# A change to a kernel

A Trainium2 kernel in Tile. Each change is traced through the code before it is run; then its result is given, and at the end why.

## The inputs

From the reference program:

~~~python
D_MODEL = 2048
BATCH = 1
SEQ = 256
DEPTH = 1
HEAD_DIM = 128
NSA_HEADS = 8
NSA_KV_HEADS = 2
CMP_LEN = 32
CMP_STRIDE = 16
CMP_HIDDEN = 2 * HEAD_DIM
SEL_BLOCK = 64
SEL_TOP_N = 16
NSA_WINDOW = 512
NSA_Q_CHUNK = 64
SWA_HEADS = 8
SWA_KV_HEADS = 2
SWA_WINDOW = 128
MOBA_HEADS = 8
MOBA_KV_HEADS = 2
MOBA_BLOCK = 256
MOBA_TOP_K = 3
MOBA_Q_CHUNK = 16
BAND_BLOCK = 128
N_BUCKETS = 32
BUCKET_MAX_DIST = 128
TOTAL_HEADS = NSA_HEADS + SWA_HEADS + MOBA_HEADS
N_BRANCHES = 3
MIX_WIDTH = NSA_HEADS * HEAD_DIM
D_FF = 4 * D_MODEL
RMS_EPS = 1e-6
NEG_INF = -1e30
FORCE_SCORE = 1e30
TINY = 1e-30
SPLIT_POINTS = tuple(int(v) for v in np.cumsum(SPLIT_SIZES)[:-1])
D_IN = sum(SPLIT_SIZES)
MEM_LEN = 256
EPS = 1e-6
POOL_WINDOWS = (2, 4, 8, 16)
POOL_GROUP_DIM = D_MODEL // 8
POOL_DIM = POOL_GROUP_DIM * len(POOL_WINDOWS)
HGRN_DK = 128
HGRN_DV = 128
HGRN_HEADS = D_MODEL // 256
HGRN_DIM = HGRN_HEADS * HGRN_DK
MIX_DIM = POOL_DIM + HGRN_DIM
IN_DIM = POOL_DIM + 4 * HGRN_DIM
def setup_inputs(seed=0):
    out = dict(first_inputs(seed))
    for name, value in second_inputs(seed + 1).items():
        if name != "x":
            out[name + "_2"] = value
    return out
def setup_inputs(seed=0):
    import zlib
    import numpy as np
    out = dict(_drawn_inputs(seed))
    spreads = {}
    factors = {'cmp_pos': 2.849,
     'swa_sinks': 8.0,
     'norm_mix': 7.232,
     'pool_scale_2': 3.863,
     'hgrn_norm_2': 8.0,
     'norm_xattn_2': 6.613,
     'norm_mem_2': 4.675,
     'norm_final_2': 7.973,
     'norm_mlp': 3.277,
     'norm_ffn_2': 8.0}
    for name, (base, spread) in spreads.items():
        noise = np.random.default_rng([zlib.crc32(name.encode()), seed]).standard_normal(out[name].shape)
        drawn = base * np.exp(spread * noise) if base else spread * noise
        out[name] = jnp.asarray(drawn.astype(out[name].dtype))
    for name, factor in factors.items():
        out[name] = (out[name] * factor).astype(out[name].dtype)
    return out
~~~

## The kernel

This version passes the check below. Parts that the changes do not touch are left out, as marked.

~~~python
import math
from contextlib import ExitStack
import numpy as np
import concourse.bass as bass
import concourse.tile as tile
from concourse import mybir
F32 = mybir.dt.float32
F32R = mybir.dt.float32r
I32 = mybir.dt.int32
U8 = mybir.dt.uint8
AF = mybir.ActivationFunctionType
ALU = mybir.AluOpType
AX = mybir.AxisListType
PSUM = bass.MemoryType.PSUM
DRAM = bass.MemoryType.DRAM
D = 2048
S = 256
P = 128
HD = 128
KK = 2
CB = 512
EPS = 1e-6
TINY = 1e-30
NEG = -1e30
N_LEVELS = 8
def _blocks(w, cols=None):
    w = np.asarray(w)
    k, n = w.shape
    w = w.reshape(k // (P * KK), KK, P, n // CB, CB)
    return np.ascontiguousarray(w.transpose(3, 0, 2, 1, 4))
def _col(v):
    v = np.asarray(v).reshape(-1)
    return np.ascontiguousarray(v.reshape(-1, P).T)
def _nat(x):
    return np.ascontiguousarray(np.asarray(x).reshape(2, P, -1).transpose(1, 0, 2))
def _trans(x):
    x = np.asarray(x).reshape(S, -1).T
    return np.ascontiguousarray(x.reshape(-1, P, S).transpose(1, 0, 2))
def _bucket(dist):
    n = np.maximum(dist, 0)
    ratio = np.log(np.maximum(n, 1).astype(np.float32) / np.float32(16)) / np.float32(math.log(8.0))
    large = np.minimum(16 + (ratio * np.float32(16)).astype(np.int32), 31)
    return np.where(n < 16, n, large)
# ... lines 44 to 73 left out
        same = (s[:, None] // (2 * w)) == (s[None, :] // (2 * w))
# ... lines 75 to 124 left out
        a["xw" + n] = _blocks(g["xattn_w" + n + "_2"][0])
    r = np.concatenate([g["router_group_2"][0], g["router_expert_2"][0]], axis=1)
    a["router"] = np.ascontiguousarray(r.reshape(16, P, 20).transpose(1, 0, 2))
    a["w_gate"] = np.stack([_blocks(g["w_gate_2"][0, e])[0] for e in range(16)])
    a["w_up"] = np.stack([_blocks(g["w_up_2"][0, e])[0] for e in range(16)])
    a["w_down"] = np.stack([_blocks(g["w_down_2"][0, e]) for e in range(16)])
    a.update(_constants())
    return a
class Operand:
    def __init__(self, alloc, kt, name, n=S):
        self.per = 1024 // n
        self.hi = [alloc([self.per, n], F32R, name + "h") for _ in range(kt // self.per)]
        self.lo = [alloc([self.per, n], F32R, name + "l") for _ in range(kt // self.per)]
    def at(self, k, ts):
        g, j = divmod(k, self.per)
        return self.hi[g][:, j, ts], self.lo[g][:, j, ts]
    def group(self, k0, n, ts):
        g, j = divmod(k0, self.per)
        return self.hi[g][:, j:j + n, ts], self.lo[g][:, j:j + n, ts]
def tile_model(ctx, tc, A, out, dbg=None, upto=99):
    nc = tc.nc
    sb = ctx.enter_context(tc.tile_pool(name="sb", bufs=1))
    ps = ctx.enter_context(tc.tile_pool(name="ps", bufs=1, space=PSUM))
    dr = ctx.enter_context(tc.tile_pool(name="dr", bufs=1, space=DRAM))
    V, SC, G, T = nc.vector, nc.scalar, nc.gpsimd, nc.tensor
    N_RAW, N_HI, N_LO, N_S4, N_S2 = 6, 4, 4, 29, 10
    N_GATHER = 4
    def s4(shape, dt=F32, name="s4"):
        return sb.tile([P] + shape, dt, tag="S4", bufs=N_S4, name=name)
    def s2(shape, dt=F32, name="s2"):
        assert int(np.prod(shape)) <= 512
        return sb.tile([P] + shape, dt, tag="S2", bufs=N_S2, name=name)
    def s1(shape, dt=F32, name="s1"):
        assert int(np.prod(shape)) <= 256
        return sb.tile([P] + shape, dt, tag="S1", bufs=4, name=name)
    def tiny(shape, dt=F32, name="tn", bufs=16):
        assert int(np.prod(shape)) <= 8
        return sb.tile([P] + shape, dt, tag="tiny", bufs=bufs, name=name)
    def keep(shape, name, dt=F32, p=P):
        return sb.tile([p] + shape, dt, tag="k_" + name, name=name)
    def const(name, eng=None, dt=F32):
        a = A[name]
        t = sb.tile(list(a.shape), dt, tag="k_" + name, name=name)
        (eng or nc.gpsimd).dma_start(t, a)
        return t
    def acc(name="acc"):
        return ps.tile([P, CB], F32, tag="acc", bufs=4, name=name)
    def misc(name="ms", dt=F32):
        return ps.tile([P, CB], dt, tag="ms", bufs=4, name=name)
    def bc(ap, n):
        return ap.unsqueeze(len(ap.shape)).to_broadcast(list(ap.shape) + [n])
    def row_all(name, off, n):
        a = A[name]
        return bass.AP(tensor=a.tensor, offset=a.offset + off, ap=[[0, P], [1, n]])
    def dump(name, ap):
        if dbg is not None and name in dbg:
            nc.sync.dma_start(dbg[name], ap)
    def wtile(src, shape, eng=None):
        raw = sb.tile([P] + shape, F32, tag="raw", bufs=N_RAW, name="raw")
        (eng or nc.sync).dma_start(raw, src)
        hi = sb.tile([P] + shape, F32R, tag="whi", bufs=N_HI, name="whi")
        SC.copy(hi, raw)
        lo = sb.tile([P] + shape, F32R, tag="wlo", bufs=N_LO, name="wlo")
        V.tensor_sub(lo, raw, hi.bitcast(F32))
        return hi, lo
    def mm3(o, x, wh, wl, first, last):
        xh, xl = x
        T.matmul(o, xh, wh, start=first, stop=False)
        T.matmul(o, xh, wl, start=False, stop=False)
        T.matmul(o, xl, wh, start=False, stop=last)
    TS = [slice(0, P), slice(P, 2 * P)]
    def dense_block(x, kt, src):
        p = [acc(), acc()]
        for kq in range(kt // KK):
            wh, wl = wtile(src[kq], [KK, CB])
            for k in range(KK):
                kk = kq * KK + k
                for t in range(2):
                    mm3(p[t], x.at(kk, TS[t]), wh[:, k], wl[:, k], kk == 0, kk == kt - 1)
        return p
    def split(dst, src, scale=None):
        h, l = dst
        if scale is None:
            SC.copy(h, src)
            V.tensor_sub(l, src, h.bitcast(F32))
        else:
            SC.mul(h, src, scale)
            V.scalar_tensor_tensor(l, src, scale, h.bitcast(F32), op0=ALU.mult, op1=ALU.subtract)
    def transposed(nat, n=4, mk=None):
        p = (mk or misc)("tp")
        for j in range(n):
            T.transpose(p[:, j * P:(j + 1) * P], nat[:, j * P:(j + 1) * P], ident)
        return p[:, :n * P].rearrange("p (j t) -> p j t", j=n)
    def operand(kt, name):
        return Operand(s4, kt, name)
    def norm_operand(dst, k0, t, nat, gain):
        p = transposed(nat)
        y = s2([4, P], name="gx")
        V.tensor_mul(y, p, bc(gain[:, k0:k0 + 4], P))
        split(dst.group(k0, 4, TS[t]), y)
    def sumsq(ss, t, j, src):
        sq = s2([CB], name="sq")
        SC.activation(sq, src, AF.Square, accum_out=ss[:, t, j:j + 1])
    def rstd_of(ss, n, name, m=2):
        v = keep([m], "rsv" + name)
        V.tensor_reduce(v, ss, op=ALU.add, axis=AX.X)
        return rstd_from(v, n, name, m)
    def rstd_from(v, n, name, m=2):
        r = keep([m], "rsr" + name)
        q = keep([m], "rsq" + name)
        V.tensor_scalar(v, v, 1.0 / n, EPS, op0=ALU.mult, op1=ALU.add)
        G.tensor_tensor(r, v, mhalf[:, 0:1].to_broadcast([P, m]), op=ALU.pow)
        V.tensor_mul(q, r, r)
        V.tensor_mul(q, q, v)
        V.tensor_scalar(q, q, -0.5, 1.5, op0=ALU.mult, op1=ALU.add)
        V.tensor_mul(r, r, q)
        return r
    def times(r, c, name):
        y = keep([r.shape[1]], name)
        V.tensor_scalar(y, r, c, None, op0=ALU.mult)
        return y
# ... lines 246 to 250 left out
    for c in range(4):
        cs = slice(4 * c, 4 * c + 4)
        xt = s4([4, S], name="xt")
        nc.sync.dma_start(xt, A["x_tr"][:, cs])
        V.tensor_mul(xt, xt, bc(gain1[:, cs], S))
        split(h1.group(4 * c, 4, slice(0, S)), xt)
    def gated(tiles, after):
        for tl in tiles:
            flat = tl.rearrange("p a b -> p (a b)") if len(tl.shape) == 3 else tl
            V.tensor_copy(flat[:, 0:1], after)
    def load_nat(name, eng, after=None):
        ts = []
        for nb in range(4):
            x = s4([2, CB], name="xn")
            if after is not None:
                gated([x], after)
            eng.dma_start(x, A[name][:, :, nb * CB:(nb + 1) * CB])
            ts.append(x)
        return ts
    def stats(tiles, name):
        ss = keep([2, 4], "ss" + name)
        for nb in range(4):
            for t in range(2):
                sumsq(ss, t, nb, tiles[nb][:, t])
        return rstd_of(ss, D, name)
    r1 = stats(load_nat("x_nat", nc.gpsimd), "n1")
    rq = times(r1, HD ** -0.5, "rq")
    rh = times(r1, 0.5, "rh")
    relb = const("rel_bias")
    oneh, mrow, brow = [s2([CB], name="b%d" % j) for j in range(3)]
    nc.gpsimd.dma_start(oneh[:32], A["c_onehot"])
    nc.gpsimd.dma_start(mrow[:24], A["c_maskrow"])
    pb = misc("pb")
    T.matmul(pb[:24, :], relb, oneh[:32], start=True, stop=True)
    V.tensor_add(brow[:24], pb[:24, :], mrow[:24])
    bdr = dr.tile([24, CB], F32, name="bdr")
    nc.gpsimd.dma_start(bdr, brow[:24])
    def bias_tile(h0, nh=4, j0=0, n=S, after=None):
        b = s4([nh, n], name="bias")
        if after is not None:
            gated([b], after)
        src = bass.AP(tensor=bdr.tensor, offset=bdr.offset + h0 * CB + 384 - j0 - n, ap=[[1, P], [CB, nh], [1, n]])
        nc.gpsimd.dma_start(b, src)
        return b
    def backward(b, h0, nh, c, n, step=1):
        base = b[:, h0, c:c + 1]
        return bass.AP(tensor=base.tensor, offset=base.offset,
                       ap=[list(base.ap[0]), [b.shape[2], nh], [-step, n]])
    def evac_nat(p, scale, mk=None):
        y = s2([CB], name="nat")
        SC.mul(y, p, scale)
        return y
    def block_T(p, dst, j0, scale):
        for t in range(2):
            tp = transposed(evac_nat(p[t], scale[:, t:t + 1]))
            V.tensor_copy(dst[:, j0:j0 + 4, TS[t]], tp)
    def evac_block(p, scale, name):
        y = s4([2, CB], name=name)
        for t in range(2):
            SC.mul(y[:, t], p[t], scale[:, t:t + 1])
        return y
    W = A["w_in"]
    akT = s4([4, S], name="akT")
    block_T(dense_block(h1, 16, W[0]), akT, 0, r1)
    def q_blocks(w, name):
        qs = []
        for j in range(2):
            q = s4([4, S], name=name)
            block_T(dense_block(h1, 16, w[j]), q, 0, rq)
            qs.append(q)
        return qs
    aqT = q_blocks(W[1:3], "aqT")
    acT = s4([4, S], name="acT")
    block_T(dense_block(h1, 16, W[3]), acT, 0, r1)
    av = evac_block(dense_block(h1, 16, W[4]), r1, "av")
    wag = s2([16, 24], name="wag")
    nc.gpsimd.dma_start(wag, A["w_agate"])
    wagh = s2([16, 24], F32R, name="wagh")
    wagl = s2([16, 24], F32R, name="wagl")
    split((wagh, wagl), wag)
    agate = keep([2, 24], "agate")
    for t in range(2):
        p = misc("pag")
        for k in range(16):
            mm3(p[:, :24], h1.at(k, TS[t]), wagh[:, k], wagl[:, k], k == 0, k == 15)
        SC.activation(agate[:, t], p[:, :24], AF.Tanh, scale=rh[:, t:t + 1])
    V.tensor_scalar(agate, agate, 0.5, 0.5, op0=ALU.mult, op1=ALU.add)
    posT = const("pos_tr")
    w2 = s2([2, 2, P], name="cmp_w2")
    nc.gpsimd.dma_start(w2, A["cmp_w2"])
    hm = const("c_headmask")
    cmask = const("c_cmpmask")
    kcm = keep([2, 15], "kcm")
    Vz = s4([8, P], name="Vz")
    for ty in range(2):
# ... lines 346 to 351 left out
        for half in range(2):
# ... lines 353 to 356 left out
            V.tensor_sub(s[:, :, 32:62], kp[:, ls], s[:, :, 0:30].bitcast(F32))
            st.append(s)
        pc = acc("pc")
        for lq in range(8):
# ... lines 361 to 373 left out
        V.scalar_tensor_tensor(z1[:30], z2[:30], 1.0, z0[:30], op0=ALU.add, op1=ALU.mult)
        pt = misc("pt")
        for k in range(2):
            T.transpose(pt[:, k * 32:k * 32 + 30], z1[:30, k * P:(k + 1) * P], ident[:30, :30])
        zT = s2([2, 30], name="zT")
        V.tensor_copy(zT, pt[:, 0:64].rearrange("p (k c) -> p k c", k=2)[:, :, :30])
        po = misc("po")
        if ty == 0:
            for k in range(2):
                T.matmul(po[:, :30], w2[:, 0, k], zT[:, k], start=k == 0, stop=k == 1)
            V.tensor_scalar(kcm.rearrange("p a b -> p (a b)"), po[:, :30], 0.5, None, op0=ALU.mult)
        else:
            ze = s2([2, 8, 16], name="ze")
            V.memset(ze, 0.0)
            for k in range(2):
                for kv in range(2):
                    src = zT[:, k, kv * 15:(kv + 1) * 15].unsqueeze(1).to_broadcast([P, 4, 15])
                    V.tensor_copy(ze[:, k, kv * 4:(kv + 1) * 4, 0:15], src)
            for k in range(2):
                T.matmul(po[:, :P], ze[:, k].rearrange("p a b -> p (a b)"), w2[:, 1, k], start=k == 0, stop=k == 1)
            V.tensor_mul(Vz, po[:, :P].unsqueeze(1).to_broadcast([P, 8, P]), bc(hm, P))
    def probs(qT, h0, kT, bias, t, gate=None, sink=None):
        nh = 4 if t == 0 else 2
        nk = P * (t + 1)
        Ps = []
        for b in range(4 // nh):
            hl = b * nh
            hh = h0 + hl
            sp = misc("sp")
            sv = sp.rearrange("p (h k) -> p h k", h=nh)
            for j in range(nh):
                T.matmul(sv[:, j], qT[:, hl + j, TS[t]], kT[:, :nk], start=True, stop=True)
            L = s2([nh, nk], name="L")
            V.tensor_add(L, sv, backward(bias, hl, nh, nk - 1, nk))
            nm = tiny([nh], name="nm")
            V.tensor_reduce(nm, L, op=ALU.max, axis=AX.X, negate=True)
            if sink is not None:
                V.tensor_tensor(nm, nm, sink[0][:, hh:hh + nh], op=ALU.min)
            sm = tiny([nh], name="sm")
            for j in range(nh):
                SC.activation(L[:, j], L[:, j], AF.Exp, bias=nm[:, j:j + 1], accum_out=sm[:, j:j + 1])
            if sink is not None:
                e = tiny([nh], name="es")
                V.tensor_add(e, sink[1][:, hh:hh + nh], nm)
                SC.activation(e, e, AF.Exp)
                V.tensor_add(sm, sm, e)
            V.tensor_scalar(sm, sm, TINY, None, op0=ALU.max)
            V.reciprocal(sm, sm)
            if gate is not None:
                V.tensor_mul(sm, sm, gate[:, hh:hh + nh])
            V.tensor_mul(L, L, bc(sm, nk))
            Ps.append(L)
        pt = s4([t + 1, CB], name="PT")
        for kb in range(t + 1):
            tp = misc("tp")
            for j in range(4):
                T.transpose(tp[:, j * P:(j + 1) * P], Ps[j // nh][:, j % nh, kb * P:(kb + 1) * P], ident)
            SC.copy(pt[:, kb], tp)
        return pt
    def pv(o, pt, v, t, first, last):
        for kb in range(t + 1):
            T.matmul(o, v[:, kb], pt[:, kb], start=first and kb == 0, stop=last and kb == t)
    def as4(p):
        return p.rearrange("p (j t) -> p j t", j=4)
    biases = [bias_tile(0), bias_tile(4)]
    bias_far = bias_tile(0, 8, S, P)
    bra = operand(8, "bra")
    ptc = s2([2, P], name="ptc")
    for t in range(2):
        sp = misc("spc")
        sv = sp[:, :P].rearrange("p (h c) -> p h c", h=8)
        for h in range(8):
            T.matmul(sv[:, h, :15], aqT[h // 4][:, h % 4, TS[t]], kcm[:, h // 4], start=True, stop=True)
        L = s2([8, 16], name="Lc")
        V.memset(L, 0.0)
        Lv = L[:, :, :15]
        c0, near = (96, 7) if t == 0 else (224, 15)
        for kv in range(2):
# ... lines 452 to 456 left out
        V.tensor_reduce(nm, Lv, op=ALU.max, axis=AX.X)
# ... lines 458 to 461 left out
        V.tensor_reduce(sm, Lv, op=ALU.add, axis=AX.X)
        V.tensor_scalar(sm, sm, TINY, None, op0=ALU.max)
        V.reciprocal(sm, sm)
        V.tensor_mul(sm, sm, agate[:, t, 0:24:3])
        V.tensor_mul(Lv, Lv, bc(sm, 15))
        tp = misc("tpc")
        T.transpose(tp[:, :P], L.rearrange("p a b -> p (a b)"), ident)
        V.tensor_copy(ptc[:, t], tp[:, :P])
    for kv in range(2):
        h0 = 4 * kv
        for t in range(2):
            psel = probs(aqT[kv], h0, akT[:, kv], biases[kv], t, gate=agate[:, t, 1:24:3])
            pwin = probs(aqT[kv], h0, akT[:, 2 + kv], biases[kv], t, gate=agate[:, t, 2:24:3])
            o = misc("o")
            pv(o, psel, av[:, :, kv * P:(kv + 1) * P], t, True, False)
            pv(o, pwin, av[:, :, 256 + kv * P:256 + (kv + 1) * P], t, False, False)
            for j in range(4):
                T.matmul(o[:, j * P:(j + 1) * P], Vz[:, h0 + j], ptc[:, t], start=False, stop=j == 3)
            split(bra.group(h0, 4, TS[t]), as4(o))
    if dbg and "bra" in dbg:
        dump_op(nc, dbg["bra"], bra)
    if upto <= 1:
        return
    snk = keep([8], "snk")
    nc.gpsimd.dma_start(snk, row_all("sinks", 0, 8))
    nsnk = keep([8], "nsnk")
    V.tensor_scalar(nsnk, snk, -1.0, None, op0=ALU.mult)
    def plain_branch(w, h_off, name, sink=None):
        p = dense_block(h1, 16, w[0])
        kT = s4([2, S], name=name + "kT")
        v = s4([2, S], name=name + "v")
        for t in range(2):
            y = s2([S], name="nat")
            SC.mul(y, p[t][:, :S], r1[:, t:t + 1])
            SC.mul(v[:, t], p[t][:, S:], r1[:, t:t + 1])
            V.tensor_copy(kT[:, :, TS[t]], transposed(y, 2))
        qT = q_blocks(w[1:3], name + "q")
        op = operand(8, name)
        for kv in range(2):
            bias = bias_tile(h_off + 4 * kv, after=qT[kv][:, 0, 0:1])
            for t in range(2):
                pp = probs(qT[kv], 4 * kv, kT[:, kv], bias, t, sink=sink)
                o = misc("o")
                pv(o, pp, v[:, :, kv * P:(kv + 1) * P], t, True, True)
                split(op.group(4 * kv, 4, TS[t]), as4(o))
        return op
    brb = plain_branch(W[5:8], 8, "brb", sink=(nsnk, snk))
    brc = plain_branch(W[8:11], 16, "brc")
    for n, op in (("brb", brb), ("brc", brc)):
        if dbg and n in dbg:
            dump_op(nc, dbg[n], op)
    if upto <= 2:
        return
    mixed = [s4([2, CB], name="mixed") for _ in range(4)]
    mixT = None
    for m, op in enumerate((bra, brb, brc)):
        if m == 2:
            mixT = operand(16, "mixT")
        for nb in range(4):
            pg = dense_block(h1, 16, W[11 + 4 * m + nb])
            gate = []
            for t in range(2):
                g = s2([CB], name="mg")
                SC.activation(g, pg[t], AF.Tanh, scale=rh[:, t:t + 1])
                gate.append(g)
            py = dense_block(op, 8, A["w_branch"][m, nb])
            for t in range(2):
# ... lines 529 to 533 left out
                if m == 2:
                    split(mixT.group(4 * nb, 4, TS[t]), transposed(mixed[nb][:, t]), 0.5)
    if dbg and "mixT" in dbg:
        dump_op(nc, dbg["mixT"], mixT)
    if upto <= 3:
        return
    gain2 = const("norm_mlp")
    x = load_nat("x_nat", nc.gpsimd, mixed[0][:, 0, 0:1])
    h2 = operand(16, "h2")
    def residual_block(nb, p, ss, h, gain):
        for t in range(2):
            V.tensor_add(x[nb][:, t], x[nb][:, t], p[t])
            finish_block(nb, t, ss, h, gain)
    def finish_block(nb, t, ss, h, gain):
        sumsq(ss, t, nb, x[nb][:, t])
        norm_operand(h, 4 * nb, t, x[nb][:, t], gain)
    def dump_x(name):
        if dbg and name in dbg:
            for nb in range(4):
                nc.sync.dma_start(dbg[name][:, :, nb * CB:(nb + 1) * CB], x[nb])
    ss2 = keep([2, 4], "ss2")
    for nb in range(4):
# ... lines 556 to 560 left out
    def mlp_in(c):
        hid = operand(16, "hid")
        for nb in range(4):
            p = dense_block(h2, 16, A["w_mlp_in"][4 * c + nb])
            for t in range(2):
                y = s2([CB], name="hn")
                SC.activation(y, p[t], AF.Relu, scale=r2[:, t:t + 1])
                V.tensor_mul(y, y, y)
                split(hid.group(4 * nb, 4, TS[t]), transposed(y))
        return hid
    gain3 = const("norm_mix_2")
# ... lines 572 to 574 left out
    for c in range(4):
        if c < 3:
            hids.append(mlp_in(c + 1))
        if c == 3:
            h3 = operand(16, "h3")
        for nb in range(4):
            if c == 3:
                gf = s2([CB], name="gf")
                gated([gf], hids[3].hi[nb].bitcast(F32)[:, 0, 0:1])
                nc.gpsimd.dma_start(gf, row_all("norm_final_row", nb * CB, CB))
            p = dense_block(hids[c], 16, A["w_mlp_out"][c, nb])
            for t in range(2):
                xt = x[nb][:, t]
                V.tensor_add(xt, xt, p[t])
                if c == 3:
                    sumsq(ssa, t, nb, xt)
                    V.tensor_mul(xt, xt, gf)
                    sumsq(ssb, t, nb, xt)
                    norm_operand(h3, 4 * nb, t, xt, gain3)
    ra = rstd_of(ssa, D, "na")
    vb = keep([2], "vb")
    V.tensor_reduce(vb, ssb, op=ALU.add, axis=AX.X)
# ... lines 597 to 603 left out
    W = A["w_in_2"]
# ... lines 605 to 609 left out
    for dst, k0 in ((lev, 0), (lev8, 8)):
        n = dst.shape[1]
        raw = s4([n, P], name="levraw")
        gated([raw], rab[:, 0:1])
        nc.gpsimd.dma_start(raw, A["c_levels"][:, k0:k0 + n])
        SC.copy(dst, raw)
    lmask = keep([N_LEVELS, P], "lmask", U8)
    lmf = s4([N_LEVELS, P], name="lmf")
    gated([lmf], rab[:, 0:1])
    nc.gpsimd.dma_start(lmf, A["c_levelmask"])
    V.tensor_copy(lmask, lmf)
    hgn = keep([P], "hgn")
    nc.gpsimd.dma_start(hgn, row_all("hgrn_norm_2", 0, P))
    mixT2 = operand(16, "mixT2")
    def hgrn_half(hb):
        l0, d, lm = [s2([CB], name="lb%d" % j) for j in range(3)]
        gated([l0, d], rab[:, 0:1])
        nc.gpsimd.dma_start(l0, row_all("hgrn_lb", hb * CB, CB))
        nc.gpsimd.dma_start(d, row_all("hgrn_lb", 1024 + hb * CB, CB))
        V.tensor_sub(d, d, l0)
        V.scalar_tensor_tensor(l0, d, -1.0, d, op0=ALU.mult, op1=ALU.max)
        SC.activation(l0, l0, AF.Exp, scale=-1.0)
        SC.activation(l0, l0, AF.Ln, bias=one)
        V.scalar_tensor_tensor(l0, d, 0.0, l0, op0=ALU.max, op1=ALU.add)
        V.tensor_sub(lm, d, l0)
        def b2(ap):
            return ap.unsqueeze(1).to_broadcast([P, 2, CB])
# ... lines 637 to 642 left out
        V.scalar_tensor_tensor(a, f, 0.0, a, op0=ALU.min, op1=ALU.subtract)
# ... lines 644 to 650 left out
        V.scalar_tensor_tensor(a, a, 0.0, b, op0=ALU.max, op1=ALU.add)
        V.tensor_sub(a, a, b2(l0))
        lf = (s4([2, CB], F32R, name="lfh"), s4([2, CB], F32R, name="lfl"))
        split(lf, a)
        def silu2(p, name):
            y = s4([2, CB], name=name)
            for t in range(2):
                th = s2([CB], name="th")
                SC.activation(th, p[t], AF.Tanh, scale=rab_h[:, t:t + 1])
                SC.mul(y[:, t], p[t], rab[:, t:t + 1])
                V.scalar_tensor_tensor(y[:, t], th, 1.0, y[:, t], op0=ALU.add, op1=ALU.mult)
            return y
# ... lines 663 to 673 left out
        for h in range(4):
# ... lines 675 to 678 left out
            for t in range(2):
                E = s4([8, P], name="E")
                for half in range(2):
                    pl = misc("pl")
                    lv = lev8 if t == 1 and half == 0 else lev[:, 4 * half:4 * half + 4]
                    T.matmul(pl, lf[0][:, t, hd], lv, start=True, stop=False)
# ... lines 685 to 688 left out
                for l in range(1, N_LEVELS):
# ... lines 690 to 692 left out
                    V.tensor_mul(ev[:, :, 1], ev[:, :, 1], qv[:, :, 1])
                E0.append(E)
                for half in range(2):
                    sp = misc("hs")
                    for j in range(4):
                        l = 4 * half + j
                        lhs, rhs = (kt, qt) if l == 0 else (E[:, l], E[:, l])
                        T.matmul(sp[:, j * P:(j + 1) * P], lhs, rhs, start=True, stop=True)
                    for j in range(4):
                        V.copy_predicated(sc[:, t], lmask[:, 4 * half + j], sp[:, j * P:(j + 1) * P])
            sp = misc("ho")
            T.matmul(sp[:, :P], E0[0][:, 0], E0[1][:, 0], start=True, stop=True)
            V.tensor_copy(sc[:, 2], sp[:, :P])
            po = misc("o")
            T.matmul(po[:, 0:P], sc[:, 0], v[:, 0, hd], start=True, stop=True)
            T.matmul(po[:, P:2 * P], sc[:, 1], v[:, 1, hd], start=True, stop=False)
# ... lines 709 to 711 left out
        for t in range(2):
# ... lines 713 to 718 left out
            V.tensor_mul(o2[t], o2[t], bc(r, P))
            split(mixT2.group(8 + 4 * hb, 4, TS[t]), transposed(o2[t].rearrange("p a b -> p (a b)")), 0.5)
    for hb in range(2):
        hgrn_half(hb)
    u = [evac_block(dense_block(h3, 16, W[8 + j]), rab, "u") for j in range(2)]
    pws = keep([8], "pws")
    nc.gpsimd.dma_start(pws, A["pool_scale_2"])
    for g in range(4):
        band = s2([2, S], name="band")
        pw = s2([2, S], name="pw")
        gated([band, pw], u[g // 2][:, 0, 0:1])
        nc.gpsimd.dma_start(band, A["c_band"][:, :, g])
        nc.gpsimd.dma_start(pw, A["pool_w"][:, g])
        pp = misc("pp")
        for c in range(2):
            cc = 2 * (g % 2) + c
# ... lines 735 to 738 left out
        V.tensor_copy(pT.rearrange("p a b -> p (a b)"), pp)
        po = misc("po")
        for dd in range(2):
            for c in range(2):
                T.matmul(po[:, dd * S:(dd + 1) * S], pw[:, c, dd * P:(dd + 1) * P], pT[:, c], start=c == 0, stop=c == 1)
        for dd in range(2):
            k = 2 * g + dd
            h, l = mixT2.at(k, slice(0, S))
            split((h, l), po[:, dd * S:(dd + 1) * S], pws[:, k:k + 1])
    if dbg and "mixT2" in dbg:
        dump_op(nc, dbg["mixT2"], mixT2)
# ... lines 750 to 754 left out
    for nb in range(4):
# ... lines 756 to 766 left out
    for c in range(4):
        mt, mn = s4([4, S], name="mt"), s4([2, CB], name="mn")
        gated([mt, mn], mixT2.lo[3].bitcast(F32)[:, 0, 0:1])
        nc.gpsimd.dma_start(mn, A["mem_nat"][:, :, c * CB:(c + 1) * CB])
        nc.gpsimd.dma_start(mt, A["mem_tr"][:, 4 * c:4 * c + 4])
        V.tensor_mul(mt, mt, bc(gm[:, 4 * c:4 * c + 4], S))
        split(memh.group(4 * c, 4, slice(0, S)), mt)
        for t in range(2):
            sumsq(ssm, t, c, mn[:, t])
# ... lines 776 to 778 left out
    for j in range(4):
# ... lines 780 to 783 left out
        block_T(dense_block(h5, 16, A["xwq"][j]), qT, 0, r5q)
        sp = misc("xs")
        for t in range(2):
            for k in range(4):
# ... lines 788 to 790 left out
        V.tensor_reduce(nm, sv, op=ALU.max, axis=AX.X, negate=True)
        L = s2([2, S], name="xL")
        for t in range(2):
            SC.activation(L[:, t], sv[:, t], AF.Exp, bias=nm[:, t:t + 1], accum_out=sm[:, t:t + 1])
        V.reciprocal(sm, sm)
        V.tensor_mul(L, L, bc(sm, S))
        tp = misc("tp")
        for mb in range(2):
            for t in range(2):
                T.transpose(tp[:, mb * S + t * P:mb * S + (t + 1) * P], L[:, t, mb * P:(mb + 1) * P], ident)
        pT = s2([2, S], name="xPT")
        V.tensor_copy(pT.rearrange("p a b -> p (a b)"), tp)
        for b in range(2):
            po = misc("xo")
            for dd in range(2):
                d0 = (2 * b + dd) * P
                for mb in range(2):
                    T.matmul(po[:, dd * S:(dd + 1) * S], v[:, mb, d0:d0 + P], pT[:, mb], start=mb == 0, stop=mb == 1)
            split(oT.group(4 * j + 2 * b, 2, slice(0, S)), po.rearrange("p (a b) -> p a b", a=2))
    gain6 = const("norm_ffn_col")
    wr = s2([16, 20], name="wr")
    gated([wr], oT.hi[0].bitcast(F32)[:, 0, 0:1])
    nc.gpsimd.dma_start(wr, A["router"])
    ss6 = keep([2, 4], "ss6")
    hn = []
    prt = [misc("prt%d" % t) for t in range(2)]
    for nb in range(4):
        p = dense_block(oT, 16, A["xwo"][nb])
        gr = s2([CB], name="gr")
        gated([gr], oT.hi[nb].bitcast(F32)[:, 0, 0:1])
        nc.gpsimd.dma_start(gr, row_all("norm_ffn_2_row", nb * CB, CB))
        hn.append((s4([2, CB], F32R, name="hnh"), s4([2, CB], F32R, name="hnl")))
        for t in range(2):
            xt = x[nb][:, t]
            V.tensor_add(xt, xt, p[t])
            sumsq(ss6, t, nb, xt)
            y = s2([4, P], name="gx")
            V.tensor_mul(y, transposed(xt), bc(gain6[:, 4 * nb:4 * nb + 4], P))
            yn = s2([CB], name="gn")
            V.tensor_mul(yn, xt, gr)
            split((hn[nb][0][:, t], hn[nb][1][:, t]), yn)
            for j in range(4):
                k = 4 * nb + j
                T.matmul(prt[t][:, :20], y[:, j], wr[:, k], start=k == 0, stop=k == 15)
    r6 = rstd_of(ss6, D, "n6")
    dump_x("x4")
    if upto <= 8:
        return
    def small(shape, name):
        return keep(shape, "rt_" + name)
    down4 = const("c_down4")
    before = const("c_before")
    iota = const("c_iota")
    ones = keep([P], "ones")
    V.memset(ones, 1.0)
    dn = down4.unsqueeze(1).to_broadcast([P, 2, 4])
    def first_max(z, name):
        m = small([2], name + "m")
        V.tensor_reduce(m, z, op=ALU.max, axis=AX.X)
        o = small([2, 4], name + "o")
        V.tensor_tensor(o, z, bc(m, 4), op=ALU.is_equal)
        V.tensor_mul(o, o, dn)
        f = small([2], name + "f")
        V.tensor_reduce(f, o, op=ALU.max, axis=AX.X)
        V.tensor_tensor(o, o, bc(f, 4), op=ALU.is_equal)
        return m, o
    lg = small([2, 20], "lg")
    for t in range(2):
        V.tensor_scalar(lg[:, t], prt[t][:, :20], r6[:, t:t + 1], None, op0=ALU.mult)
    gm4, gs4 = small([2], "gm"), small([2], "gs")
# ... lines 861 to 864 left out
    V.tensor_reduce(gs4, pg, op=ALU.add, axis=AX.X)
    V.reciprocal(gs4, gs4)
    V.tensor_mul(pg, pg, bc(gs4, 4))
    ptop, oh = first_max(pg, "g")
    le = small([2, 4, 4], "le")
    V.tensor_mul(le, lg[:, :, 4:20].rearrange("p t (g e) -> p t g e", g=4), bc(oh, 4))
    sel = small([2, 4], "sel")
    V.tensor_reduce(sel, le.rearrange("p t g e -> p t e g"), op=ALU.add, axis=AX.X)
    v1, oh1 = first_max(sel, "a")
    V.scalar_tensor_tensor(sel, oh1, NEG, sel, op0=ALU.mult, op1=ALU.add)
    v2, oh2 = first_max(sel, "b")
    e2, w1 = small([2], "e2"), small([2], "w1")
    V.tensor_sub(e2, v2, v1)
    SC.activation(e2, e2, AF.Exp)
    V.tensor_scalar(w1, e2, 1.0, None, op0=ALU.add)
    V.reciprocal(w1, w1)
    V.tensor_mul(w1, w1, ptop)
    r6h, r62 = times(r6, 0.5, "r6h"), small([2], "r62")
    V.tensor_mul(r62, r6, r6h)
    V.tensor_mul(w1, w1, r62)
    V.tensor_mul(e2, e2, w1)
    comb = small([2, 5], "comb")
    V.tensor_mul(oh1, oh1, bc(w1, 4))
    V.tensor_mul(oh2, oh2, bc(e2, 4))
    V.tensor_add(comb[:, :, 0:4], oh1, oh2)
    V.tensor_copy(comb[:, :, 4], r6h)
    pr = misc("pr")
    T.matmul(pr[:, 0:4], before, oh[:, 0], start=True, stop=True)
    T.matmul(pr[:, 4:8], before, oh[:, 1], start=True, stop=False)
    T.matmul(pr[:, 4:8], ones, oh[:, 0], start=False, stop=True)
    T.matmul(pr[:, 8:12], ones, oh[:, 0], start=True, stop=False)
    T.matmul(pr[:, 8:12], ones, oh[:, 1], start=False, stop=True)
    rk4, rank = small([2, 4], "rk4"), small([2], "rank")
    V.tensor_mul(rk4, pr[:, 0:8].rearrange("p (t g) -> p t g", t=2), oh)
    V.tensor_reduce(rank, rk4, op=ALU.add, axis=AX.X)
    def gather(slot0, members):
        n = len(members)
        N = n * P
        sel = [(s2 if n <= 4 else s4)([n, P], F32R, name="Pm") for _ in range(2)]
        for t in range(2):
            for m, member in enumerate(members):
                V.tensor_scalar(sel[t][:, m], iota[:, slot0:slot0 + P], rank[:, t:t + 1], member[:, t],
                                op0=ALU.is_equal, op1=ALU.mult)
        per = 1024 // N
        hi = [s4([per, N], F32R, name="hgh") for _ in range(16 // per)]
        lo = [s4([per, N], F32R, name="hgl") for _ in range(16 // per)]
        kb = CB // N
        for k0 in range(0, 16, kb):
            for part, op in ((0, hi), (1, lo)):
                pg = acc("pg")
                for j in range(kb):
                    b, c = divmod(k0 + j, 4)
                    for t in range(2):
                        T.matmul(pg[:, j * N:(j + 1) * N], hn[b][part][:, t, c * P:(c + 1) * P],
                                 sel[t].rearrange("p a b -> p (a b)"), start=t == 0, stop=t == 1)
                dst = op[k0 // per][:, k0 % per:k0 % per + kb].rearrange("p a b -> p (a b)")
                if part == 0:
                    SC.copy(dst, pg)
                else:
                    V.tensor_copy(dst, pg)
        got = []
        for m in range(n):
            tp = acc("tp")
            for t in range(2):
                T.transpose(tp[:, TS[t]], sel[t][:, m].bitcast(F32), ident)
            back = s1([2, P], F32R, name="back")
            V.tensor_copy(back.rearrange("p a b -> p (a b)"), tp[:, :S])
            pc = acc("pc")
            for t in range(2):
                T.matmul(pc[:, :5], sel[t][:, m].bitcast(F32), comb[:, t], start=t == 0, stop=t == 1)
            cs = tiny([5], name="cs")
            V.tensor_copy(cs, pc[:, :5])
            ms = slice(m * P, (m + 1) * P)
            got.append((lambda k, ms=ms: (hi[k // per][:, k % per, ms], lo[k // per][:, k % per, ms]), cs, back))
        return got
    def experts(hg, cs, back, weights, last=False):
        ya = [misc("ya") for _ in range(4)]
        for e in range(4):
            wg, wu, wd, eng = weights(e)
            pp = []
            for w in (wg, wu):
                p = acc("gu")
                for kq in range(8):
                    wh, wl = wtile(w[kq], [KK, CB], eng)
                    for k in range(KK):
                        kk = kq * KK + k
                        mm3(p, hg(kk), wh[:, k], wl[:, k], kk == 0, kk == 15)
                pp.append(p)
            sg, hid = s2([CB], name="sg"), s2([CB], name="hid")
            SC.activation(sg, pp[0], AF.Tanh, scale=cs[:, 4:5])
            V.scalar_tensor_tensor(hid, sg, 1.0, pp[0], op0=ALU.add, op1=ALU.mult)
            V.scalar_tensor_tensor(hid, hid, cs[:, e:e + 1], pp[1], op0=ALU.mult, op1=ALU.mult)
            hh, hl = s2([4, P], F32R, name="hh"), s2([4, P], F32R, name="hl")
            split((hh, hl), transposed(hid, 4, acc))
            for nb in range(4):
                for kq in range(2):
                    wh, wl = wtile(wd[nb, kq], [KK, CB], eng)
                    for k in range(KK):
                        kk = kq * KK + k
                        mm3(ya[nb], (hh[:, kk], hl[:, kk]), wh[:, k], wl[:, k],
                            e == 0 and kk == 0, e == 3 and kk == 3)
        for nb in range(4):
            yh, yl = s2([CB], F32R, name="yh"), s2([CB], F32R, name="yl")
            split((yh, yl), ya[nb])
            for t in range(2):
                po = acc("un")
                T.matmul(po, back[:, t], yh, start=True, stop=False)
                T.matmul(po, back[:, t], yl, start=False, stop=True)
                V.tensor_add(x[nb][:, t], x[nb][:, t], po)
    def static(g):
        return lambda e: (A["w_gate"][4 * g + e], A["w_up"][4 * g + e], A["w_down"][4 * g + e], nc.sync)
    for g0 in range(0, 4, N_GATHER):
        got = gather(0, [oh[:, :, g:g + 1] for g in range(g0, g0 + N_GATHER)])
        for g in range(g0, g0 + N_GATHER):
            experts(*got[g - g0], static(g))
    late = got[-1][1][:, 0:1]
    over, osum = small([4], "over"), small([2], "osum")
    V.tensor_scalar(over, pr[:, 8:12], 128.0, None, op0=ALU.is_gt)
    V.tensor_reduce(osum[:, 0:1], over, op=ALU.add, axis=AX.X)
    gi = small([4], "gi")
    V.tensor_scalar(gi, down4, -1.0, 4.0, op0=ALU.mult, op1=ALU.add)
    V.tensor_mul(gi, gi, over)
    V.tensor_reduce(osum[:, 1:2], gi, op=ALU.add, axis=AX.X)
    oint = keep([2], "rt_oint", I32)
    V.tensor_copy(oint, osum)
    mem4, member = small([2, 4], "mem4"), small([2, 1], "member")
    V.tensor_mul(mem4, oh, over.unsqueeze(1).to_broadcast([P, 2, 4]))
    V.tensor_reduce(member[:, :, 0], mem4, op=ALU.add, axis=AX.X)
    any_over = nc.values_load(oint[0:1, 0:1], min_val=0, max_val=1)
    which = nc.values_load(oint[0:1, 1:2], engines=(mybir.EngineType.Activation,), min_val=0, max_val=3)
    with tc.If(any_over > 0):
        def dyn(name, e):
            w = A[name][bass.ds(which * 4 + e, 1)]
            return w.rearrange("a b c p k n -> (a b) c p k n") if len(w.shape) == 6 else w.rearrange(
                "a b p k n -> (a b) p k n")
        got = gather(P, [member])
        experts(*got[0], lambda e: (dyn("w_gate", e), dyn("w_up", e), dyn("w_down", e), nc.scalar))
    dump_x("x5")
    ss7 = keep([2, 4], "ss7")
    for nb in range(4):
        for t in range(2):
            sumsq(ss7, t, nb, x[nb][:, t])
    r7 = rstd_of(ss7, D, "n7")
    for nb in range(4):
        gr = s2([CB], name="gr")
        gated([gr], late)
        nc.gpsimd.dma_start(gr, row_all("norm_final_2_row", nb * CB, CB))
        for t in range(2):
            xt = x[nb][:, t]
            V.scalar_tensor_tensor(xt, xt, r7[:, t:t + 1], gr, op0=ALU.mult, op1=ALU.mult)
            nc.sync.dma_start(out[TS[t], nb * CB:(nb + 1) * CB], xt)
def dump_op(nc, dst, op):
    n = len(op.hi)
    for g in range(n):
        nc.sync.dma_start(dst[0, :, g * op.per:(g + 1) * op.per], op.hi[g].bitcast(F32))
        nc.sync.dma_start(dst[1, :, g * op.per:(g + 1) * op.per], op.lo[g].bitcast(F32))
def _launch(inputs, build):
    import concourse.bacc as _bacc
    import concourse.tile as _tile
    from concourse.bass_utils import run_bass_kernel_spmd as _run
    arrays = {f"in_{k}": v for k, v in _prepare(inputs).items()}
    nc = _bacc.Bacc("TRN2", target_bir_lowering=False, num_devices=1)
    A = {k[3:]: nc.dram_tensor(k, v.shape, mybir.dt.from_np(v.dtype), kind="ExternalInput").ap()
         for k, v in arrays.items()}
    out = nc.dram_tensor("out", (S, D), F32, kind="ExternalOutput").ap()
    with _tile.TileContext(nc) as tc, ExitStack() as ctx:
        tile_model(ctx, tc, A, out)
    r = _run(nc, [arrays], core_ids=[0])
    return r.results[0]["out"].reshape(1, S, D)
def kernel(**inputs):
    return _launch(inputs, tile_model)
~~~

## The check

Each version is built for the chip and then run in the instruction-level simulator with its race detector on. The run must end, and the outputs must be finite and agree with the reference within bounds. A version can fail by a data race, a semaphore race, a deadlock, NaN or inf, wrong values, a read of memory that it has not written, or a refusal by the build. The simulator fills memory that was never written with NaN and refuses most reads of bytes that still belong to an earlier tile. Tile gives a tile its slot at its first write; tiles of one tag take their slots in the order in which the code first writes them, while other ready work may be reordered; a deadlock over slots is found when the kernel is built.

## Change 1, to the kernel above

~~~diff
--- before.py
+++ after.py
@@ -147,13 +147,16 @@
     ps = ctx.enter_context(tc.tile_pool(name="ps", bufs=1, space=PSUM))
     dr = ctx.enter_context(tc.tile_pool(name="dr", bufs=1, space=DRAM))
     V, SC, G, T = nc.vector, nc.scalar, nc.gpsimd, nc.tensor
-    N_RAW, N_HI, N_LO, N_S4, N_S2 = 6, 4, 4, 29, 10
+    N_RAW, N_HI, N_LO, N_S4, N_S2 = 6, 4, 4, 26, 6
+    N_L = 6
     N_GATHER = 4
     def s4(shape, dt=F32, name="s4"):
         return sb.tile([P] + shape, dt, tag="S4", bufs=N_S4, name=name)
     def s2(shape, dt=F32, name="s2"):
         assert int(np.prod(shape)) <= 512
         return sb.tile([P] + shape, dt, tag="S2", bufs=N_S2, name=name)
+    def own(tag, bufs, shape, dt=F32):
+        return sb.tile([P] + shape, dt, tag=tag, bufs=bufs, name=tag)
     def s1(shape, dt=F32, name="s1"):
         assert int(np.prod(shape)) <= 256
         return sb.tile([P] + shape, dt, tag="S1", bufs=4, name=name)
@@ -170,7 +173,9 @@
     def acc(name="acc"):
         return ps.tile([P, CB], F32, tag="acc", bufs=4, name=name)
     def misc(name="ms", dt=F32):
-        return ps.tile([P, CB], dt, tag="ms", bufs=4, name=name)
+        return ps.tile([P, CB], dt, tag="ms", bufs=3, name=name)
+    def turn(name="tr"):
+        return ps.tile([P, CB], F32, tag="tr", bufs=1, name=name)
     def bc(ap, n):
         return ap.unsqueeze(len(ap.shape)).to_broadcast(list(ap.shape) + [n])
     def row_all(name, off, n):
@@ -211,7 +216,7 @@
             SC.mul(h, src, scale)
             V.scalar_tensor_tensor(l, src, scale, h.bitcast(F32), op0=ALU.mult, op1=ALU.subtract)
     def transposed(nat, n=4, mk=None):
-        p = (mk or misc)("tp")
+        p = (mk or turn)("tp")
         for j in range(n):
             T.transpose(p[:, j * P:(j + 1) * P], nat[:, j * P:(j + 1) * P], ident)
         return p[:, :n * P].rearrange("p (j t) -> p j t", j=n)
@@ -297,7 +302,7 @@
         return bass.AP(tensor=base.tensor, offset=base.offset,
                        ap=[list(base.ap[0]), [b.shape[2], nh], [-step, n]])
     def evac_nat(p, scale, mk=None):
-        y = s2([CB], name="nat")
+        y = own("nat", 3, [CB])
         SC.mul(y, p, scale)
         return y
     def block_T(p, dst, j0, scale):
@@ -403,7 +408,7 @@
             sv = sp.rearrange("p (h k) -> p h k", h=nh)
             for j in range(nh):
                 T.matmul(sv[:, j], qT[:, hl + j, TS[t]], kT[:, :nk], start=True, stop=True)
-            L = s2([nh, nk], name="L")
+            L = own("L", N_L, [nh, nk])
             V.tensor_add(L, sv, backward(bias, hl, nh, nk - 1, nk))
             nm = tiny([nh], name="nm")
             V.tensor_reduce(nm, L, op=ALU.max, axis=AX.X, negate=True)
@@ -491,7 +496,7 @@
         kT = s4([2, S], name=name + "kT")
         v = s4([2, S], name=name + "v")
         for t in range(2):
-            y = s2([S], name="nat")
+            y = own("nat", 3, [CB])[:, :S]
             SC.mul(y, p[t][:, :S], r1[:, t:t + 1])
             SC.mul(v[:, t], p[t][:, S:], r1[:, t:t + 1])
             V.tensor_copy(kT[:, :, TS[t]], transposed(y, 2))
@@ -813,6 +818,7 @@
     nc.gpsimd.dma_start(wr, A["router"])
     ss6 = keep([2, 4], "ss6")
     hn = []
+    hdr = dr.tile([P, 4, 2, CB], F32, name="hdr")
     prt = [misc("prt%d" % t) for t in range(2)]
     for nb in range(4):
         p = dense_block(oT, 16, A["xwo"][nb])
@@ -820,18 +826,19 @@
         gated([gr], oT.hi[nb].bitcast(F32)[:, 0, 0:1])
         nc.gpsimd.dma_start(gr, row_all("norm_ffn_2_row", nb * CB, CB))
         hn.append((s4([2, CB], F32R, name="hnh"), s4([2, CB], F32R, name="hnl")))
+        yn = s4([2, CB], name="yn")
         for t in range(2):
             xt = x[nb][:, t]
             V.tensor_add(xt, xt, p[t])
             sumsq(ss6, t, nb, xt)
             y = s2([4, P], name="gx")
             V.tensor_mul(y, transposed(xt), bc(gain6[:, 4 * nb:4 * nb + 4], P))
-            yn = s2([CB], name="gn")
-            V.tensor_mul(yn, xt, gr)
-            split((hn[nb][0][:, t], hn[nb][1][:, t]), yn)
+            V.tensor_mul(yn[:, t], xt, gr)
+            split((hn[nb][0][:, t], hn[nb][1][:, t]), yn[:, t])
             for j in range(4):
                 k = 4 * nb + j
                 T.matmul(prt[t][:, :20], y[:, j], wr[:, k], start=k == 0, stop=k == 15)
+        nc.gpsimd.dma_start(hdr[:, nb], yn)
     r6 = rstd_of(ss6, D, "n6")
     dump_x("x4")
     if upto <= 8:
@@ -897,7 +904,7 @@
     rk4, rank = small([2, 4], "rk4"), small([2], "rank")
     V.tensor_mul(rk4, pr[:, 0:8].rearrange("p (t g) -> p t g", t=2), oh)
     V.tensor_reduce(rank, rk4, op=ALU.add, axis=AX.X)
-    def gather(slot0, members):
+    def gather(slot0, members, hn):
         n = len(members)
         N = n * P
         sel = [(s2 if n <= 4 else s4)([n, P], F32R, name="Pm") for _ in range(2)]
@@ -938,7 +945,7 @@
             got.append((lambda k, ms=ms: (hi[k // per][:, k % per, ms], lo[k // per][:, k % per, ms]), cs, back))
         return got
     def experts(hg, cs, back, weights, last=False):
-        ya = [misc("ya") for _ in range(4)]
+        ya = [misc("ya") for _ in range(3)] + [turn("ya")]
         for e in range(4):
             wg, wu, wd, eng = weights(e)
             pp = []
@@ -974,7 +981,7 @@
     def static(g):
         return lambda e: (A["w_gate"][4 * g + e], A["w_up"][4 * g + e], A["w_down"][4 * g + e], nc.sync)
     for g0 in range(0, 4, N_GATHER):
-        got = gather(0, [oh[:, :, g:g + 1] for g in range(g0, g0 + N_GATHER)])
+        got = gather(0, [oh[:, :, g:g + 1] for g in range(g0, g0 + N_GATHER)], hn)
         for g in range(g0, g0 + N_GATHER):
             experts(*got[g - g0], static(g))
     late = got[-1][1][:, 0:1]
@@ -997,7 +1004,13 @@
             w = A[name][bass.ds(which * 4 + e, 1)]
             return w.rearrange("a b c p k n -> (a b) c p k n") if len(w.shape) == 6 else w.rearrange(
                 "a b p k n -> (a b) p k n")
-        got = gather(P, [member])
+        hr = []
+        for nb in range(4):
+            yn = s4([2, CB], name="yn")
+            nc.gpsimd.dma_start(yn, hdr[:, nb])
+            hr.append((s4([2, CB], F32R, name="hnh"), s4([2, CB], F32R, name="hnl")))
+            split(hr[nb], yn)
+        got = gather(P, [member], hr)
         experts(*got[0], lambda e: (dyn("w_gate", e), dyn("w_up", e), dyn("w_down", e), nc.scalar))
     dump_x("x5")
     ss7 = keep([2, 4], "ss7")
~~~

### Trace

**Step 1. Hunks in order.**
- Pool constants: S4 29 to 26 slots of 4 KiB, S2 10 to 6 slots of 2 KiB, new `N_L = 6`.
- New helper `own(tag, bufs, shape)`.
- PSUM: "ms" 4 to 3, new tag "tr" with one bank.
- `transposed` defaults to `turn`.
- `evac_nat` and the `y` of `plain_branch` move to tag "nat", 3 slots.
- `L` in `probs` moves to tag "L", 6 slots.
- Router loop: DRAM tile `hdr`, `yn` becomes one S4 `[2, CB]` tile per `nb`, DMA to `hdr[:, nb]`.
- `gather` takes `hn` as a parameter.
- `experts`: `ya` is three "ms" and one "tr".
- Inside the `If`: `yn` reloaded from `hdr`, split into `hr`, passed to `gather`.

**Step 2. Space and new names.** PSUM is 4 + 3 + 1 = 8 banks. SBUF was 29·4 + 10·2 = 136 KiB for these tags and is 26·4 + 6·2 + 3·2 + 6·2 = 134 KiB, so it shrinks. `L` is `[4,128]` or `[2,256]`, 2 KiB either way. `own("nat", 3, [CB])[:, :S]` is a view of 256 columns; `transposed(y, 2)` slices 0:128 and 128:256, both written by `SC.mul`.

**Step 3. "tr" with one bank.** Is one `turn` tile ever held while a second is needed? `block_T`, `norm_operand`, `mlp_in`, `plain_branch` and the router loop each fill it and read it at once by an evacuation. In `experts`, `ya[3]` holds it over all four `e`, but the inner call is `transposed(hid, 4, acc)`. The final `split((yh, yl), ya[nb])` frees it before the next expert. No crossing.

**Step 4. "ms" with three banks.** `prt` holds two through the router loop; that loop's transpose now uses "tr", and `dense_block` uses "acc". `pr` then takes a third. In `experts`, `pr` is live because `V.tensor_scalar(over, pr[:, 8:12], ...)` stands after the experts: `pr` plus three `ya` is four for three banks. Does it lock? `over` depends on `pr` alone, so it is ready work and can run ahead; then `pr` goes. The same count existed before (5 for 4), so far reordering is something the passing version already needed. In `probs` and its callers, `sp`, `tp` and `o` live briefly, and in cross attention `sp`, `tp`, `po` are at most three.

**Step 5. S2 with six.** Biases: `oneh`, `mrow`, `brow`, 3. Gate weights: 3. Compression: `w2`, three z tiles, then `zT` and, for `ty` = 1, `ze`, at most about 5 at once. `ptc` plus `Lc`, 2; `L` and "nat" no longer compete. Mix: two `mg`. Router: `wr`, `gr`, `sq`, `gx`, 4. Experts: `sg`, `hid`, `hh`, `hl`, 4, then `yh`, `yl`. In `hgrn_half` parts are left out, and its S2 count cannot be closed from the print.

**Step 6. S4 with 26, attention and mix.** NSA branch: `h1` 8, `akT` 1, `aqT` 2, `av` 1, `Vz` 1, biases 3, `bra` 4, two `PT`: 22. `brc` at `kv` = 1: `h1` 8, `bra` 4, `brb` 4, `kT`, `v`, one `q`, `op` 4, bias, `PT`: 25. Mix with m = 0: 8 + 12 + 4 = 24; with m = 2: 8 + 4 + 4 + 8 = 24. All fit.

**Step 7. S4 in the MLP.** `mlp_in(c + 1)` stands before the output of `hids[c]`. For c = 0: `x` 4, `h2` 8, `hids[0]` 8, `hids[1]` 8 = 28, over 26. The first write of `hids[1].hi[3]` blocks, with the "tr" bank held by its transpose. What frees a slot? The four blocks `dense_block(hids[0], 16, A["w_mlp_out"][0, nb])` read only `hids[0]`. They need "acc", freed once both Relus have read p (two S2 slots), the weight tags, and `V.tensor_add(xt, xt, p[t])`. They need neither "tr" nor a new S4 or S2 tile, so they can run ahead and `hids[0]` releases eight. For c = 1 the case is the same. For c = 2, `h2` has its last read in the dense block of `nb` = 3, before the two last tiles are needed. At c = 3: 4 + 8 + 8 = 20.

**Step 8. S4 in cross attention.** `x` 4, `h5` 8, `memh` 8, and `oT` gains two per `j`. At j = 1, 22 + `kT`, `v`, `qT` = 25; `kT` and `qT` are free after the scores, so the hi tile of `oT` is the 24th and the lo tile the 25th. At j = 2, 24 + `kT` + `v` = 26, and `qT` is the 27th. The scores need `qT`, so nothing inside j = 2 frees a slot. Does j = 3? Lines 780 to 783 are left out; they evidently build `kT` and `v` from `memh`. The blocked `qT` holds "tr" with its first transpose. Its two "nat" tiles were written, so "acc" is empty. The K and V dense blocks of j = 3 need two acc banks each, four in all, and no S4 write before their matmuls. They are the last readers of `memh`; once they complete, eight slots return and `qT` proceeds. At j = 3 `memh` has gone already. This closes under reordering, narrowly.

**Step 9. S4 in the gather.** For n = 4, `per` = 2, giving 8 `hgh` + 8 `hgl`; with `x` 4 and `hn` 8 that is 28. Formerly `hn` was read again in the `If`. Now `gather(P, [member], hr)` reads `hr`, so `hn[0]` ends after k0 = 3 (4 + 8 + 4 = 16 live at that point), `hn[1]` after 7, and by k0 = 15 about 22 to 24 remain. It fits. Router loop: 4 + 8 + 8 + `yn` = 21 or 22. In the `If`: `x` 4, `hr` 8, `yn` 1 or 2, four gathered tiles: under 20.

**Step 10. The DRAM round trip.** `V.tensor_mul(yn[:, t], xt, gr)` writes both halves for t = 0, 1 before `nc.gpsimd.dma_start(hdr[:, nb], yn)`. All four `nb` are written, and the `If` reads exactly `hdr[:, 0..3]`, `[P, 2, CB]` float32 on both sides, so no cast arises. The Trainium skill's DMA page says two DMAs on one queue are not ordered and the reader must wait for the writer's semaphore. Here `hdr` is a pool tile accessed through its own slices, so the dependency is tracked and that wait is produced. `yn` is not refilled until its store is done, as that DMA is among its accessors.

**Step 11. The branch.** `any_over` is loaded without an engine list, so the Pool queue has its value too; `which` is used only by the `nc.scalar` loads. `split(hr[nb], yn)` repeats the same copy and subtraction on the same float32 bits, so `hr` equals the old `hn`. F32R tiles are rounded by `SC.copy` and `V.tensor_sub` writing F32R, as elsewhere. Tile sizes match `hn[b][part][:, t, c * P:(c + 1) * P]`.

**Step 12. HGRN.** At the second half: `x` 4, `h3` 8, `mixT2` 2 (the other six are first written later) and `lev` 1, 15 in all, leaving 11 for `lf` 2, q, k, v, gate and two `E`. The visible tiles fit; the left-out lines are not judged.

**Step 13. Weighing.** Values are unchanged and PSUM accumulation groups keep their own banks. The only real threat is a slot deadlock: `qT` at j = 2 in cross attention first, the MLP's 28 tiles second. The K and V blocks of j = 3 fit in four acc banks and free `memh`, while the `w_mlp_out` blocks free `hids[0]`. The riskiest new access is the `hdr` read in the `If`, closed by the tracked `nc.gpsimd.dma_start(hdr[:, nb], yn)`. The forecast is a pass, with deadlock as the alternative.

Verdict before the run: it passes the check (chance of passing: 75 in 100).

### Result

The version passed the check.

## Why change 1 passed

A near version deadlocked:

~~~text
DeadlockException: Deadlock detected!
Tile xqT_15981 (needed by I-16135, InstTensorCopy from kernel.py::309) is waiting for a slot of tag 'S4' of pool 'sb' (bufs=24); all of that tag's slots are held by h5h_14374, h5h_14375, h5h_14376, h5h_14377, h5l_14378, h5l_14379, h5l_14380, h5l_14381, memhh_15075, memhh_15076, memhh_15077, memhh_15078, memhl_15079, memhl_15080, memhl_15081, memhl_15082, oTh_15148, oTl_15152, xkT_15669, xn_5845, xn_5848, xn_5851, xn_5854, xv_15978.
[cut]
~~~

From that version to this one (the hunks that bear on the fault; 10 others are left out):

~~~diff
--- before.py
+++ after.py
@@ -148,5 +148,5 @@
     dr = ctx.enter_context(tc.tile_pool(name="dr", bufs=1, space=DRAM))
     V, SC, G, T = nc.vector, nc.scalar, nc.gpsimd, nc.tensor
-    N_RAW, N_HI, N_LO, N_S4, N_S2 = 6, 4, 4, 24, 6
+    N_RAW, N_HI, N_LO, N_S4, N_S2 = 6, 4, 4, 26, 6
     N_L = 6
     N_GATHER = 4
~~~

Cross attention is where the near version ran out of slots of tag S4. The near message lists 24 holders: four `xn`, eight `h5`, eight `memh`, one `oT` pair, `xkT` and `xv`. That is j = 1, and `xqT` is the 25th tile for `bufs=24`. The scores need `xqT`, and `memh` still has K and V readers for j = 2 and j = 3. Running ahead, the four "acc" banks could likely take only the blocks of j = 2: V's evacuation needs another S4 tile, and K and Q leave "acc" only through the three "nat" slots, so likely nothing frees a slot.

The changed line is `N_RAW, N_HI, N_LO, N_S4, N_S2 = 6, 4, 4, 26, 6`. At j = 1 the 25 tiles fit. At j = 2 the count is 4 + 8 + 8 + 4 + 2 = 26, and `xqT` is the 27th. Here the K and V blocks of j = 3 are the last readers of `memh`; they need four "acc" banks and no S4 tile, so they can run ahead and free eight slots.

The gather holds by `got = gather(P, [member], hr)`: each `hn` pair can die as it is read. Kept alive for the `If`, it would make 4 + 8 + 16 = 28 tiles for 26 slots (not run).

The deciding rule, that a tile waits for a slot of its tag while all of them are held, comes from the message and the task's account of Tile.

On a chip. No chip run of this version is shown, and a pass in the simulator leaves that open.

The trace in hindsight. Step 8 decided it: it found `qT` as the 27th tile at j = 2 and the escape through the K and V blocks of j = 3. The near message confirms its inventory at j = 1, with `xkT` and `xv` held before `xqT`. Step 8 inferred the source of `kT` and `v` from lines left out; the message confirms their names and order, not their operands. Steps 5 and 12 also rested on left-out lines (compression, `hgrn_half`). The pass settles, for the build and simulator, the doubts on "ms", on S2 with six slots, and on the MLP's 28 tiles in step 7.

To carry over. When a change cuts the slots of a shared tag, count live tiles at each loop trip; where the count exceeds the slots, check whether the last readers of an older tile can run with the remaining PSUM banks and no new slot of that tag.
